# A change to a kernel

A Trainium2 kernel in raw Bass. Each change is traced through the code before it is run; then its result is given, and at the end why.

## The inputs

From the reference program:

~~~python
D_MODEL = 1024
BATCH = 1
SEQ = 256
DEPTH = 2
GRID_W = 64
ROPE_THETA = 10000.0
NORM_EPS = 1e-6
Q_BLOCK = 128
GDN_HEADS = 4
GDN_DK = 128
GDN_DV = 128
GDN_CONV = 5
GDN_CHUNK = 64
DIFF_HEADS = 4
DIFF_DQK = 64
DIFF_DV = 2 * DIFF_DQK
GQA_HEADS = 8
GQA_KV = 2
GQA_DH = 64
N_BRANCH = 3
GDN_W = GDN_HEADS * GDN_DV
DIFF_W = DIFF_HEADS * DIFF_DV
GQA_W = GQA_HEADS * GQA_DH
GDN_QKV = GDN_HEADS * (2 * GDN_DK + GDN_DV)
IN_SIZES = (
    GDN_QKV,
    GDN_W,
    2 * GDN_HEADS,
    2 * GDN_HEADS,
    DIFF_HEADS * 2 * DIFF_DQK,
    DIFF_HEADS * 2 * DIFF_DQK,
    DIFF_W,
    GQA_HEADS * GQA_DH,
    GQA_KV * GQA_DH,
    GQA_KV * GQA_DH,
    N_BRANCH * D_MODEL,
)
IN_COLS = sum(IN_SIZES)
N_GROUPS = 4
EXPERTS_PER_GROUP = 8
N_EXPERTS = N_GROUPS * EXPERTS_PER_GROUP
TOPK = 2
EXPERT_FF = 512
MOE_BLOCK = 256
kernel_name = 'hybrid_gdn_diff_axialgqa_hiermoe_encoder'
~~~

The reference program's inputs, by name, type and shape:

~~~text
x: float32 [1, 256, 1024]
attn_norm_w: float32 [2, 1024]
w_in: float32 [2, 1024, 7440]
gdn_conv_w: float32 [2, 5, 1536]
gdn_a_log: float32 [2, 2, 4]
gdn_dt_bias: float32 [2, 2, 4]
gdn_norm_w: float32 [2, 128]
diff_lambda: float32 [2, 4, 64]
diff_norm_w: float32 [2, 128]
gqa_q_norm_w: float32 [2, 64]
gqa_k_norm_w: float32 [2, 64]
w_branch_a: float32 [2, 512, 1024]
w_branch_b: float32 [2, 512, 1024]
w_branch_c: float32 [2, 512, 1024]
w_out: float32 [2, 1024, 1024]
ffn_norm_w: float32 [2, 1024]
router_group_w: float32 [2, 1024, 4]
router_group_b: float32 [2, 4]
router_expert_w: float32 [2, 1024, 32]
router_expert_b: float32 [2, 32]
expert_w_gate: float32 [2, 32, 1024, 512]
expert_w_up: float32 [2, 32, 1024, 512]
expert_w_down: float32 [2, 32, 512, 1024]
final_norm_w: float32 [1024]
~~~

## The kernel

This version passes the check below. Parts that the changes do not touch are left out, as marked.

~~~python
import concourse.bass as bass
from concourse import mybir
from contextlib import ExitStack
import math
F32 = mybir.dt.float32
F32R = mybir.dt.float32r
BF16 = mybir.dt.bfloat16
I32 = mybir.dt.int32
ALU = mybir.AluOpType
ACT = mybir.ActivationFunctionType
AX = mybir.AxisListType
P = 128
# ... lines 13 to 15 left out
KC = D_MODEL // P
# ... lines 17 to 24 left out
CAP = 32
ROUTER = 8 + 32
ROUNDS = SEQ // CAP
SETS = 3
# ... lines 29 to 34 left out
U_CQ, U_CKV, U_DQ, U_DK, U_DV, U_GQ, U_GK, U_GV, U_Z = range(9)
ORDER = (2, 1, 0)
U_GATE0, U_BRANCH, U_GATE1 = (9, 12, 15), (11, 14, 17), (10, 13, 16)
U_OUT = 18
N_FIXED = 20
K_IDENT, K_ONES, K_UF, K_UB, K_SF, K_SB = (128 * n for n in range(6))
K_FIRST = 768
K_LEVEL = K_FIRST + 2 * 32
K_SAME = K_LEVEL + 2 * (LEVELS - 1) * 64
K_UNIT = K_SAME + HEADS
K_COSD = K_UNIT + 32
K_SIND, K_COSG, K_SING = K_COSD + 128, K_COSD + 256, K_COSD + 384
K_IOTA = K_COSD + 512
K_LAM = K_IOTA + SEQ
K_THR = K_LAM + 4
K_HALF = K_THR + 8
K_INDEX = K_HALF + 16
K_ALL = K_INDEX + 1
def shape_constants():
    import numpy as np
    c = np.zeros((P, K_ALL), np.float32)
    r, j = np.arange(P)[:, None], np.arange(P)[None, :]
    c[:, K_IDENT:K_IDENT + P] = r == j
    c[:, K_ONES:K_ONES + P] = 1
    c[:, K_UF:K_UF + P] = r <= j
    c[:, K_UB:K_UB + P] = r >= j
    c[:, K_SF:K_SF + P] = r < j
    c[:, K_SB:K_SB + P] = r > j
    part, row = np.arange(P) // 32, np.arange(P) % 32
    cols = np.arange(32)
    c[:, K_SAME:K_SAME + HEADS] = part[:, None] == np.arange(HEADS)
    c[:, K_UNIT:K_UNIT + 32] = row[:, None] == cols
    for d in range(2):
        for n in range(LEVELS):
            s = 1 << n
            first = cols[(cols >> n & 1) == d]
            second = (row >> n & 1) != d
            if n == 0:
                pair = (row[:, None] >> 1 == cols >> 1) & ((row & 1) == d)[:, None] & ((cols & 1) != d)
                c[:, K_FIRST + d * 32:K_FIRST + (d + 1) * 32] = -1.0 * pair
            else:
                pair = (row[:, None] // (2 * s) == first // (2 * s)) & second[:, None]
                m = (part[:, None] == np.arange(HEADS))[:, :, None] & pair[:, None, :]
                at = K_LEVEL + (d * (LEVELS - 1) + n - 1) * 64
                c[:, at:at + 64] = m.reshape(P, 64)
    def rope(pos, dim):
        inv = np.float32(1.0) / np.power(np.float32(10000.0), np.arange(0, dim, 2, dtype=np.float32) / np.float32(dim))
        ang = pos.astype(np.float32)[:, None] * inv[None, :].astype(np.float32)
        cos, sin = np.cos(ang), np.sin(ang)
        return np.concatenate([cos, cos], 1), np.concatenate([-sin, sin], 1)
    pos = np.arange(SEQ)
    cd, sd = rope(pos, 64)
    cr, sr = rope(pos // 64, 32)
    cc, sc = rope(pos % 64, 32)
    for at, t in ((K_COSD, cd), (K_SIND, sd), (K_COSG, np.concatenate([cr, cc], 1)), (K_SING, np.concatenate([sr, sc], 1))):
        c[:, at:at + 128] = t.reshape(NT, P, 64).transpose(1, 0, 2).reshape(P, 128)
    c[:, K_IOTA:K_IOTA + SEQ] = np.arange(SEQ)
    for l in range(2):
        init = 0.8 - 0.6 * math.exp(-0.3 * l)
        c[:, K_LAM + 2 * l] = init
        c[:, K_LAM + 2 * l + 1] = 1.0 - init
    c[:, K_THR:K_THR + ROUNDS] = CAP * np.arange(ROUNDS)
    c[:, K_THR] = -1
    c[:, K_HALF:K_HALF + 16] = -0.5
    c[:, K_INDEX] = np.arange(P)
    return c
def encoder_trunk(nc, x, attn_norm_w, w_in, gdn_conv_w, gdn_a_log, gdn_dt_bias, gdn_norm_w, diff_lambda, diff_norm_w,
                  gqa_q_norm_w, gqa_k_norm_w, w_branch_a, w_branch_b, w_branch_c, w_out, ffn_norm_w, router_group_w,
                  router_group_b, router_expert_w, router_expert_b, expert_w_gate, expert_w_up, expert_w_down,
                  final_norm_w, consts, out):
    depth = w_in.shape[0]
    top = ExitStack()
    start_of = {}
    def sb(name, cols, dt=F32):
        start_of[name] = (nc.sbuf_base + 31) // 32 * 32
        return top.enter_context(nc.sbuf_tensor(name, [P, cols], dt))
    def rounded(name, tensor, at, *dims):
        t = nc.alloc_sbuf_tensor_at(name, [P, math.prod(dims)], F32R, offset=start_of[tensor] + 4 * at)
        return view(t, 0, *dims)
    ring = sb("ring", RING * 4096)
    x_sb = sb("x_sb", NT * D_MODEL)
    hT = sb("hT", KC * SEQ)
# ... lines 117 to 122 stand in the diff
    par = sb("par", 1320)
    small = sb("small", 768)
    nbi = sb("nbi", N_EXPERTS, I32)
    ps = [top.enter_context(nc.psum_tensor(f"ps{i}", [P, 512], F32)) for i in range(8)]
    def view(t, at, *dims):
        n = math.prod(dims)
        v = t[:, at:at + n]
        if len(dims) == 1:
            return v
        names = "abcd"[:len(dims)]
        return v.rearrange(f"p ({' '.join(names)}) -> p {' '.join(names)}", **dict(zip(names, dims)))
    ident = cst[:, K_IDENT:K_IDENT + P]
    ones = cst[:, K_ONES:K_ONES + P]
    cum = [cst[:, K_UF:K_UF + P], cst[:, K_UB:K_UB + P]]
    strict = [cst[:, K_SF:K_SF + P], cst[:, K_SB:K_SB + P]]
    def level(direction, n):
        at = K_LEVEL + (direction * (LEVELS - 1) + n - 1) * 64
        return cst[:, at:at + 64].rearrange("p (a n) -> p a n", a=HEADS)
    first = cst[:, K_FIRST:K_FIRST + 64].rearrange("p (d c) -> p d c", d=2)
    same = cst[:, K_SAME:K_SAME + HEADS]
    unit = cst[:, K_UNIT:K_UNIT + 32]
    X = view(x_sb, 0, NT, D_MODEL)
    HT = view(hT, 0, KC, SEQ)
    XN = view(xn, 0, NT, D_MODEL)
    p_at = [0]
    def param(*dims):
        v = view(par, p_at[0], *dims)
        p_at[0] += math.prod(dims)
        return v
    g_ffns = [param(KC), param(KC)]
    columns_in = param(TAPS * 12 + 2 * KC)
    convw, g_attn, g_router = columns_in[:, 0:60], columns_in[:, 60:68], columns_in[:, 68:76]
    dt_bias, a_log = param(8), param(8)
    n_gdn, n_diff = param(1), param(1)
    lamv_flat = param(256)
    lamv = lamv_flat.rearrange("p (a b d) -> p a b d", a=2, b=2)
    qn_w, kn_w = param(64), param(64)
    rw = param(KC, 64)
    rb = param(ROUTER)
    wba = param(KC, 16)
    convrows = param(128)
    assert p_at[0] <= 1320
    s_at = [0]
    def tiny(*dims):
        v = view(small, s_at[0], *dims)
        s_at[0] += math.prod(dims)
        return v
    ss, rstd = tiny(NT), tiny(NT)
    beta, gg = tiny(2, NT, HEADS), tiny(2, NT, HEADS)
    sp_a, sp_b = tiny(2, NT, HEADS), tiny(2, NT, HEADS)
    aexp = tiny(8)
    bar = tiny(NT, 16)
    gc, gtot, egc, kdec = tiny(16), tiny(16), tiny(16), tiny(16)
    lprod, lsum, lexp = tiny(2, 64), tiny(2), tiny(2)
    nlam, ndl = tiny(1), tiny(1)
    hss, hrs = tiny(16), tiny(16)
    qss, qrs = tiny(NT, HEADS), tiny(NT, HEADS)
    mx, nmx, rsum, rinv = tiny(2, 4), tiny(2, 4), tiny(2, 4), tiny(2, 4)
    rl = tiny(2, 2)
    yss, yrs = tiny(16), tiny(16)
    logit = tiny(NT, ROUTER)
    gmax8 = tiny(NT, 8)
    gexp, gsum, gprob, ngm = tiny(NT, 4), tiny(NT), tiny(NT), tiny(NT)
    gother = tiny(NT, N_GROUPS)
    emask, etop = tiny(NT, N_EXPERTS), tiny(NT, 8)
    e1, esum, w01 = tiny(NT), tiny(NT), tiny(NT, 2)
    assert s_at[0] <= 768, s_at[0]
    idx = top.enter_context(nc.sbuf_tensor("idx", [P, NT * 8], mybir.dt.uint32))
    idx3 = idx[:, :].rearrange("p (t k) -> p t k", t=NT)
    exact = top.enter_context(nc.sbuf_tensor("exact", [P, 3 * P], BF16))
    strict_bf, ones_bf = exact[:, 0:P], exact[:, P:2 * P]
    assigned_bf = exact[:, 2 * P:2 * P + NT * N_EXPERTS].rearrange("p (t e) -> p t e", t=NT)
    hot = view(arena, 2880, 5, NT, N_EXPERTS)
    weight, posn, hotw, hot0, hot1 = (hot[:, n] for n in range(5))
    hots = hot[:, 3:5]
    pair_sum = view(arena, 3700, ROUTER)
    XT, routed = view(xn, 0, KC, SEQ), view(arena, 2048, SEQ)
    nbf = view(arena, 3296, N_EXPERTS)
    over = view(arena, 3328, N_EXPERTS, 8)
    jend, jstart = view(arena, 3584, N_EXPERTS), view(arena, 3616, N_EXPERTS)
# ... lines 203 to 258 left out
    xg = view(arena, 576, KC, CAP)
# ... lines 260 to 284 left out
    (m_sel, m_gathered, m_rows, m_turned, m_xg, m_tw, m_selwT, m_gu, m_sg, m_hid, m_hid_turned, m_hidT, m_down, m_y,
     m_end, m_scattered, m_chain, m_jobs, m_jobs_turned) = (
        sem("m_" + n) for n in ("selected", "gathered", "rows_copied", "rows_turned", "xg", "selw_turned", "selwT", "gate_up", "silu",
                                "hidden", "hidden_turned", "hiddenT", "down", "y", "end", "scattered", "chain", "jobs", "jobs_turned"))
    m_gate = sem("m_gate_done")
    HALVED = 3 * ((N_EXPERTS - 1) % SETS) + 2
    m_land_half = sem("expert_landed_second_half")
    m_land = [sem(f"expert_landed{n}") for n in range(3 * SETS + 2)]
# ... lines 293 to 301 left out
    def load_unit(sp, l, u):
# ... lines 303 to 312 left out
        elif u == U_CKV:
            src = w_in[l:l + 1, :, C_CKV:C_CKV + 256].rearrange("o (c p) n -> p (o c) n", c=KC)
            dst = unit8(u)[:, :, 0:256]
        elif u >= U_OUT:
# ... lines 317 to 361 left out
    def load_expert(sp, l, e, n):
# ... lines 363 to 369 left out
        if n == HALVED:
            sp.dma_start(dst[:, :, 0:2], src[:, :, 0:2]).then_inc(m_land[n], 16)
            sp.dma_start(dst[:, :, 2:4], src[:, :, 2:4]).then_inc(m_land_half, 16)
        else:
            sp.dma_start(dst, src).then_inc(m_land[n], 16)
    def load_tenth(sp, l, half):
        w = expert_w_gate.rearrange("l e (p c) f -> (l e) p c f", c=KC)
        src = w[bass.ds(l * N_EXPERTS + SETS, 1)].rearrange("o p c f -> p o c f")
        dst = tenth[:, :].rearrange("p (o c f) -> p o c f", o=1, c=KC)
        part = slice(4 * half, 4 * half + 4)
        sp.dma_start(dst[:, :, part], src[:, :, part]).then_inc(m_land[3 * SETS], 16)
    def load_eleventh(sp, l):
        w = expert_w_up.rearrange("l e (p c) f -> (l e) p c f", c=KC)
        src = w[bass.ds(l * N_EXPERTS + SETS, 1)].rearrange("o p c f -> o p c f")
        sp.dma_start(eleventh[:, :].rearrange("p (o c f) -> p o c f", o=1, c=KC), src).then_inc(m_land[3 * SETS + 1], 16)
# ... lines 385 to 705 left out
    for l in range(depth):
# ... lines 707 to 728 left out
        ended = {u: 8 * n + 7 for n, u in enumerate(streamed)}
        EARLY = 16
        used_at.update({u: (f_used, q + 1) for u, q in ended.items()})
# ... lines 732 to 741 left out
        with nc.Block() as block:
# ... lines 743 to 747 left out
            def _(pe):
# ... lines 749 to 780 left out
                def fill(kind, g, w):
# ... lines 782 to 795 left out
                    elif kind == "tok":
# ... lines 797 to 842 left out
            def _(act):
# ... lines 844 to 861 left out
                def empty(kind, g, w):
# ... lines 863 to 869 left out
                    elif kind == "tok":
# ... lines 871 to 908 left out
            def _(v):
# ... lines 910 to 964 left out
                def weigh(s):
# ... lines 966 to 969 left out
                    elif s >= 2:
# ... lines 971 to 1049 left out
        with nc.Block() as block:
# ... lines 1051 to 1208 left out
            def _(act):
                def early_high(q):
# ... lines 1211 to 1215 left out
                    elif q >= 4:
# ... lines 1217 to 1418 left out
        with nc.Block() as block:
# ... lines 1420 to 1428 left out
            def _(pe):
# ... lines 1430 to 1435 left out
                def product(u):
                    for j in range(8):
                        q = ended[u] - 7 + j
# ... lines 1439 to 1484 left out
            def _(act):
# ... lines 1486 to 1492 left out
                def gates(k, n):
                    act.wait_ge(f_used, ended[(U_GATE0, U_GATE1)[n][k]] + 1)
# ... lines 1495 to 1504 left out
                follows = {first + 1: [(high, 2)], first + 3: [(squares,)], first + 5: [(silu_z,)], first + 7: [(gates, 0, 0)],
                           ended[U_BRANCH[0]] + 3: [(high, 1)], ended[U_GATE0[1]] + 3: [(high, 0)]}
                for k in range(3):
                    for n in range(2):
                        if (k, n) != (0, 0):
                            follows.setdefault(ended[(U_GATE0, U_GATE1)[n][k]] + 3, []).append((gates, k, n))
# ... lines 1511 to 1528 left out
            def _(v):
# ... lines 1530 to 1561 left out
                def merge(k, n):
                    v.wait_ge(f_used, ended[U_BRANCH[k]] + 1 - (4 if n == 0 else 0))
# ... lines 1564 to 1573 left out
                follows = {first + 2: [(low, 2)], first + 4: [(root_b,)], first + 6: [(norm_b,)], first + 8: [(root_a,)], first + 10: [(norm_a,)],
                           first + 12: [(gated_a,)], ended[U_BRANCH[0]] + 4: [(low, 1)], ended[U_GATE0[1]] + 4: [(low, 0)]}
                for k in range(3):
                    follows.setdefault(ended[U_BRANCH[k]] - 1, []).append((merge, k, 0))
                    if k < 2:
                        follows.setdefault(ended[U_BRANCH[k]] + 2, []).append((merge, k, 1))
                for q, (u, j) in enumerate(chunks):
                    if q < first:
                        continue
                    if q > first:
                        v.wait_ge(f_hi, q + 1)
                        v.tensor_tensor(chunk(u, j, low=True), chunk(u, j), high_of(q).bitcast(F32), ALU.subtract).then_inc(f_lo, 1)
                    for f, *args in follows.get(q, []):
                        f(*args)
                for c in range(3):
                    v.wait_ge(f_hi, len(chunks) + c + 1)
                    v.tensor_tensor(w_lo[U_OUT % UNITS][:, c * 512:(c + 1) * 512], unit8(U_OUT)[:, c], o_w_hi[:, c].bitcast(F32),
                                    ALU.subtract).then_inc(f_lo, 1)
                v.wait_ge(f_yh, 4)
                v.tensor_tensor(mergedT_lo[:, 0:2].rearrange("p c t -> p (c t)"), ps[0][:, :],
                                mergedT_hi[:, 0:2].rearrange("p c t -> p (c t)").bitcast(F32), ALU.subtract).then_inc(f_yl, 1)
            @block.gpsimd
            def _(pool):
                pool.tensor_tensor(ysq, yb.rearrange("p t n -> p (t n)"), yb.rearrange("p t n -> p (t n)"), ALU.mult).then_inc(f_sq_b, 1)
                roots(pool, f_asked, f_root, [yrs[:, 0:8], yrs[:, 8:16]])
                cleared(pool, "c_", "d_", "g_", "e_")
        h_t, h_mh, h_ml, h_hi, h_lo, h_used, h_x, h_sq, h_xt, h_xt_act, h_xt_dve, h_xn, h_chain = (
            sem_again("h_" + n, "e_" + old) for n, old in (
                ("turned", "gc"), ("merged_high", "gc_copied"), ("merged_low", "gc_rows"), ("w_high", "kk"), ("w_low", "diff"), ("w_used", "exp"),
                ("residual", "masked"), ("squares", "lt"), ("x_turned", "y"), ("xT_act", "ym"), ("xT_dve", "z"), ("xn", "updated"), ("chain", "chain")))
        h_asked, h_root, h_gain = (sem_again("h_" + n, "e_" + old) for n, old in (("root_asked", "u"), ("root", "v"), ("router_gain", "kd")))
        used_at.update({U_OUT + n: (h_used, KC * (n + 1)) for n in range(2)})
        chunks = [(U_OUT + n, c) for n in range(2) for c in range(KC)]
        h_r, h_rt, h_rs, h_gm, h_ge, h_e1, h_ev, h_a, h_pos, h_nb = (
            sem_again("h_" + n, "e_" + old) for n, old in (
                ("router", "s"), ("router_copied", "s_copied"), ("router_turned", "ks"), ("group_max", "r"), ("group_exp", "o"), ("pair", "small"),
                ("pair_exp", "qk_masked"), ("assigned", "inverse_turned"), ("pos", "dt"), ("jobs_counted", "jobs")))
        def x_half(n):
            return X[:, :, n * 512:(n + 1) * 512]
        bank_a, bank_b, bank_c, bank_d = ps[4:8]
        wd = [expert_slot(3 * k + 2).rearrange("p (c n) -> p c n", c=4) for k in range(SETS)]
        h_kept = sem_again("h_residual_kept", "e_x_spread")
        def gate_up(k):
            pair = ring[:, 3 * k * 4096:(3 * k + 2) * 4096] if k < 2 else view(arena, 3872, 8192)
            return pair.rearrange("p (u c g f) -> p u c g f", u=2, c=KC, g=4)
        def jobs(eng, body, apart=0):
            J = eng.alloc_register(f"jobs{l}")
            eng.reg_mov(J, 1)
            def of_expert(i, k):
                n = eng.value_load(nbi[0:1, bass.ds(i * SETS + k, 1)], min_val=1, max_val=ROUNDS)
                with eng.Fori(0, n) as r:
                    body(eng.snap(J), i, k, r)
                    eng.reg_add(J, J, 1)
            for i in range(apart):
                for k in range(SETS):
                    of_expert(i, k)
            with eng.Fori(apart, N_EXPERTS // SETS) as i:
                for k in range(SETS):
                    of_expert(i, k)
            for k in range(N_EXPERTS % SETS):
                of_expert(N_EXPERTS // SETS, k)
            eng.free_register(J)
        with nc.Block() as block:
            @block.sync
            def _(sp):
                load_expert(sp, l, SETS - 1, RING + 1)
                sp.wait_ge(f_m, 12)
                load_expert(sp, l, SETS - 1, RING)
                sp.wait_ge(h_t, 2)
                load_expert(sp, l, SETS - 1, RING + 2)
                for n in range(3, 5):
                    sp.wait_ge(*used_at[last_unit(n)])
                    load_expert(sp, l, 1, n)
                sp.wait_ge(h_used, 2 * KC)
                load_tenth(sp, l, 1)
                sp.wait_ge(h_xn, NT)
                sp.wait_ge(h_kept, 1)
                load_tenth(sp, l, 0)
                sp.wait_ge(h_nb, 1)
                ended = sp.alloc_register(f"jobs_ended{l}")
                sp.reg_mov(ended, 0)
                def count(i, k):
                    n = sp.value_load(nbi[0:1, bass.ds(i * SETS + k, 1)], min_val=1, max_val=ROUNDS)
                    sp.reg_add(ended, ended, n)
# ... lines 1658 to 1664 stand in the diff
                    sp.wait_ge(m_down, sp.snap(ended))
                    load(i, 3 * k + 2)
                def next_expert(i, n):
                    load_expert(sp, l, (i + 1) * SETS + n // 3, n)
                def next_unit(i, n):
                    if n < UNITS:
                        load_unit(sp, l + 1, n)
                def next_but_one(i, n):
                    load_expert(sp, l, (i + 2) * SETS if n < 2 else (i + 1) * SETS + n // 3, n)
                for k in range(SETS):
                    refill(0, k, next_but_one)
                if l + 1 == depth:
                    sp.dma_start(fw, final_norm_w.rearrange("(o d) -> o d", o=1).broadcast_to([P, D_MODEL])).then_inc(z_w, 16)
                for k in range(SETS):
                    refill(1, k, next_expert, pair=k > 0)
                with sp.Fori(2, N_EXPERTS // SETS - 1) as i:
                    for k in range(SETS):
                        refill(i, k, next_expert)
                for k in range(N_EXPERTS % SETS):
                    refill(N_EXPERTS // SETS - 1, k, next_expert)
                if l + 1 < depth:
                    count(N_EXPERTS // SETS - 1, 2)
                    for k in range(N_EXPERTS % SETS):
                        refill(N_EXPERTS // SETS, k, next_unit)
                sp.free_register(ended)
                if l + 1 < depth:
                    project_sync(sp, l + 1)
                else:
                    for t in range(NT):
                        sp.wait_ge(z_y, t + 1)
                        sp.dma_start(out[0, t * P:(t + 1) * P, :], fin[:, t]).then_inc(z_out, 16)
                    sp.wait_ge(z_out, 16 * NT)
            @block.tensor
            def _(pe):
                def turn_x(n):
                    for t in range(NT):
                        pe.wait_ge(h_x, 2 * n + t + 1)
                        for c in range(4):
                            ins = pe.transpose(ps[2 * n + c // 2][:, (c % 2) * SEQ + t * P:(c % 2) * SEQ + (t + 1) * P],
                                               X[:, t, n * 512 + c * P:n * 512 + (c + 1) * P], ident)
                            if t == NT - 1 and c % 2:
                                ins.then_inc(h_xt, 1)
                def router(n):
                    pe.wait_ge(h_xt_act, n + 1)
                    pe.wait_ge(h_xt_dve, n + 1)
                    for c in range(4 * n, 4 * n + 4):
                        part = slice(64 * (c % 2), 64 * (c % 2) + 64)
                        ins = pe.matmul(ps[4][part, 0:SEQ], rw[:, c], XT[:, c], start=(c < 2), stop=(c >= KC - 2))
                    return ins
                def turn_merged():
                    pe.wait_ge(f_m, 12)
                    for c in range(4, KC):
                        for t in range(NT):
                            ins = pe.transpose(ps[c // 2][:, (c % 2) * SEQ + t * P:(c % 2) * SEQ + (t + 1) * P],
                                               merged[:, t, c * P:(c + 1) * P], ident)
                        if c % 2:
                            ins.then_inc(h_t, 1)
                for q, (u, c) in enumerate(chunks):
                    if q == 3:
                        turn_merged()
                    if c >= 2:
                        pe.wait_ge(h_ml, c // 2)
                    if q >= 3:
                        pe.wait_ge(h_lo, q - 2)
                    w, w_low = o_w_hi[:, q % 3], w_lo[u % UNITS][:, c * 512:(c + 1) * 512]
                    for t in range(NT):
                        bank, tok = ps[4 + 2 * (u - U_OUT) + t][:, :], slice(t * P, (t + 1) * P)
                        pe.matmul(bank, mergedT_hi[:, c, tok], w, start=(c == 0), stop=False)
                        pe.matmul(bank, mergedT_hi[:, c, tok], w_low, start=False, stop=False)
                        ins = pe.matmul(bank, mergedT_lo[:, c, tok], w, start=False, stop=(c == KC - 1))
                    ins.then_inc(h_used, 1)
                    if q == KC + 2:
                        turn_x(0)
                    if q == KC + 4:
                        pe.wait_ge(h_gain, 2)
                        router(0)
                turn_x(1)
                router(1).then_inc(h_r, 1)
                pe.wait_ge(h_rt, 1)
                for t in range(NT):
                    ins = pe.matmul(ps[5][:, 128 + t * ROUTER:128 + (t + 1) * ROUTER], routed[:, t * P:(t + 1) * P], pair_sum, start=True, stop=True)
                ins.then_inc(h_rs, 1)
                def residual(q):
                    return pe.matmul(ps[q][:, :].rearrange("p (t n) -> p t n", t=NT), ident, X[:, :, q * 256:(q + 1) * 256], start=True, stop=True)
                for q in range(3):
                    residual(q)
                pe.wait_ge(h_a, 1)
                pe.matmul(ps[5][:, 0:32], strict_bf, assigned_bf[:, 0], start=True, stop=True)
                pe.matmul(ps[5][:, 32:64], strict_bf, assigned_bf[:, 1], start=True, stop=False)
                pe.matmul(ps[5][:, 32:64], ones_bf, assigned_bf[:, 0], start=False, stop=True)
                pe.matmul(ps[5][:, 64:96], ones_bf, assigned_bf[:, 0], start=True, stop=False)
                pe.matmul(ps[5][:, 64:96], ones_bf, assigned_bf[:, 1], start=False, stop=True).then_inc(h_pos, 1)
                def gather(J):
                    pe.wait_ge(m_sel, J)
                    for t in range(NT):
                        for g in range(4):
                            ins = pe.matmul(bank_a[32 * g:32 * g + 32, 0:256], sel[:, t], XN[:, t, g * 256:(g + 1) * 256],
                                            start=(t == 0), stop=(t == NT - 1))
                    ins.then_inc(m_gathered, 1)
                def turn(J):
                    pe.wait_ge(m_rows, J)
                    for h in range(2):
                        ins = pe.transpose(bank_a[:, 256 + h * P:256 + (h + 1) * P], rows[:, h * P:(h + 1) * P], ident)
                    ins.then_inc(m_turned, 1)
                def scatter():
                    for t in range(NT):
                        for q in range(4):
                            part = slice(32 * q, 32 * q + 32)
                            ins = pe.matmul(ps[q][:, t * 256:(t + 1) * 256], selwT[part, t], ymoe[part],
                                            start=False, stop=True, skip_group_check=True)
                    return ins
                def job(J, i, k, r):
# ... lines 1777 to 1798 stand in the diff
                    pe.wait_ge(m_hid, J)
                    for c in range(4):
                        for g in range(4):
                            part = slice(32 * g, 32 * g + 32)
                            ins = pe.matmul(bank_c[part, c * CAP:(c + 1) * CAP], hid[:, c * 32:(c + 1) * 32], ident[:, part], start=True, stop=True)
                    ins.then_inc(m_hid_turned, 1)
                    turn(pe.snap(J + 1))
                    pe.wait_ge(m_hidT, J)
                    for t in range(NT):
                        ins = pe.transpose(bank_c[:, 256 + t * P:256 + (t + 1) * P], selw[:, t].rearrange("p g s -> p (g s)"), ident)
                    ins.then_inc(m_tw, 1)
                    pe.wait_ge(m_land[3 * k + 2], landing)
                    for c in range(4):
                        if c == 2 and 3 * k + 2 == HALVED:
                            pe.wait_ge(m_land_half, landing)
                        for q in range(4):
                            ins = pe.matmul(bank_d[32 * q:32 * q + 32, 0:256], hidT[:, c], wd[k][:, c, q * 256:(q + 1) * 256],
                                            start=(c == 0), stop=(c == 3))
                    ins.then_inc(m_down, 1)
                pe.wait_ge(h_xn, NT)
                gather(1)
                residual(3).then_inc(h_kept, 1)
                turn(1)
                pe.matmul(ps[6][:, 0:SEQ], ident, XN[:, 0, 0:SEQ], start=True, stop=True)
                pe.wait_ge(m_jobs, 1)
                for n in range(2):
                    ins = pe.transpose(bank_c[0:1, 256 + n * P:256 + (n + 1) * P], jf[:, n:n + 1], ident)
                ins.then_inc(m_jobs_turned, 1)
                jobs(pe, job, apart=2)
                pe.wait_ge(m_end, 2)
                scatter().then_inc(m_scattered, 1)
                if l + 1 < depth:
                    project_tensor(pe, l + 1)
            @block.scalar
            def _(act):
                def xT_out(n):
                    act.wait_ge(h_xt, 2 * n + 2)
                    act.activation(XT[:, 4 * n + 2:4 * n + 4].rearrange("p c t -> p (c t)"), ps[2 * n + 1][:, :], ACT.Copy).then_inc(h_xt_act, 1)
                for q, (u, c) in enumerate(chunks):
                    if q < 3:
                        continue
                    if q == 5:
                        for n in (2, 3):
                            act.wait_ge(h_t, n - 1)
                            act.activation(mergedT_hi[:, 2 * n:2 * n + 2].rearrange("p c t -> p (c t)"), ps[n][:, :], ACT.Copy).then_inc(h_mh, 1)
                    if c == 0:
                        unit_landed(act, l, u)
                    act.wait_ge(h_used, q - 2)
                    act.activation(o_w_hi[:, q % 3], unit8(u)[:, c], ACT.Copy).then_inc(h_hi, 1)
                    if q == KC + 5:
                        xT_out(0)
                act.wait_ge(h_x, 3)
                act.activation(junk[:, 0], X[:, 0], ACT.Square, accum_out=ss[:, 0:1]).then_inc(h_sq, 1)
                xT_out(1)
                act.wait_ge(h_r, 1)
                act.activation(routed, ps[4][:, 0:SEQ], ACT.Copy).then_inc(h_rt, 1)
                act.wait_ge(h_root, 1)
                act.wait_ge(h_x, 4)
                for t in range(NT):
                    act.activation(XN[:, t].rearrange("p (c f) -> p c f", c=KC), X[:, t].rearrange("p (f c) -> p c f", c=KC), ACT.Copy,
                                   scale=rstd[:, t:t + 1]).then_inc(h_xn, 1)
                act.wait_ge(h_gm, 1)
                for t in range(NT):
                    ins = act.activation(gexp[:, t], logit[:, t, 0:4], ACT.Exp, bias=ngm[:, t:t + 1], accum_out=gsum[:, t:t + 1])
                ins.then_inc(h_ge, 1)
                act.wait_ge(h_e1, 1)
                act.activation(e1, e1, ACT.Exp).then_inc(h_ev, 1)
                def job(J, i, k, r):
                    act.wait_ge(m_gu, J)
                    act.activation(sg, bank_b[:, 0:P], ACT.Silu).then_inc(m_sg, 1)
                    act.wait_ge(m_hid_turned, J)
                    act.activation(hidT.rearrange("p c s -> p (c s)"), bank_c[:, 0:P], ACT.Copy).then_inc(m_hidT, 1)
                    act.wait_ge(m_down, J)
                    act.activation(ymoe, bank_d[:, 0:256], ACT.Copy).then_inc(m_y, 1)
                act.wait_ge(h_nb, 1)
                jobs(act, job)
                act.drain().then_inc(m_end, 1)
                act.wait_ge(m_scattered, 1)
                for q in (0, 2):
                    act.activation(X[:, :, q * 256:(q + 1) * 256], ps[q][:, :].rearrange("p (t n) -> p t n", t=NT), ACT.Copy).then_inc(m_x, 1)
# ... lines 1879 to 1884 left out
            def _(v):
# ... lines 1886 to 1955 left out
                def rows_out(J):
                    v.wait_ge(m_gathered, J)
                    v.tensor_copy(rows, bank_a[:, 0:256]).then_inc(m_rows, 1)
                def gained(J):
                    v.wait_ge(m_turned, J)
                    v.tensor_tensor(xg.rearrange("p (g h) s -> p h g s", h=2), bank_a[:, 256:512].rearrange("p (h g s) -> p h g s", h=2, g=4),
# ... lines 1962 to 1998 left out
                def select_job(J):
                    e_next = v.value_load(jobtab[0:1, 0, bass.ds(J, 1)], min_val=0, max_val=N_EXPERTS - 1)
                    r_next = v.value_load(jobtab[0:1, 1, bass.ds(J, 1)], min_val=0, max_val=ROUNDS - 1)
                    select(e_next, r_next)
                select_job(1)
                def job(J, i, k, r):
                    e = i * SETS + k
# ... lines 2006 to 2008 left out
                    rows_out(v.snap(J + 1))
                    v.wait_ge(m_sg, J)
                    v.tensor_tensor(hid.rearrange("p (c f) -> p f c", c=4), bank_b[:, P:2 * P].rearrange("p (f c) -> p f c", c=4),
                                    sg.rearrange("p (f c) -> p f c", c=4), ALU.mult).then_inc(m_hid, 1)
                    gained(v.snap(J + 1))
                    select_job(v.snap(J + 1))
                    v.wait_ge(m_tw, J)
# ... lines 2016 to 2070 left out
~~~

## The check

Each version is built for the chip and then run in the instruction-level simulator with its race detector on. The run must end, and the outputs must be finite and agree with the reference within bounds. A version can fail by a data race, a semaphore race, a deadlock, NaN or inf, wrong values, a read of memory that it has not written, or a refusal by the build. The simulator fills memory that was never written with NaN and refuses most reads of bytes that still belong to an earlier tile.

## Change 1, to the kernel above

~~~diff
--- before.py
+++ after.py
@@ -117,6 +117,8 @@
     assert start_of["hT"] == start_of["x_sb"] + 4 * NT * D_MODEL
     tenth = nc.alloc_sbuf_tensor_at("tenth_slot", [P, 4096], F32, offset=start_of["x_sb"])
     eleventh = sb("eleventh_slot", 4096)
+    assert start_of["eleventh_slot"] == start_of["x_sb"] + 4 * 4096
+    spare_pair = nc.alloc_sbuf_tensor_at("spare_pair", [P, 2 * 4096], F32, offset=start_of["x_sb"])
     xn = sb("xn", NT * D_MODEL)
     cst = sb("cst", K_ALL)
     arena = sb("arena", 16160)
@@ -1658,7 +1660,7 @@
                 def refill(i, k, load, pair=True):
                     count(i, k)
                     if pair:
-                        sp.wait_ge(m_gate, sp.snap(ended))
+                        sp.wait_ge(m_gate if isinstance(i, int) and (i, k) == (0, 0) else m_gu, sp.snap(ended))
                         load(i, 3 * k)
                         sp.wait_ge(m_gu, sp.snap(ended))
                         load(i, 3 * k + 1)
@@ -1777,22 +1779,28 @@
                     pe.wait_ge(m_xg, J)
                     landing = i * 16 + 16 if isinstance(i, int) else pe.snap(i * 16 + 16)
                     w = gate_up(k)
-                    spare = [t[:, :].rearrange("p (c g f) -> p c g f", c=KC, g=4) for t in (tenth, eleventh)]
-                    for u in range(2):
-                        from_spare = k == 0 and isinstance(i, int) and i == 1
-                        if from_spare:
-                            pe.wait_ge(m_land[3 * SETS + u], (32, 16)[u])
-                        elif k == 0:
-                            pe.wait_ge(m_land[u], max(i * 16, 16) if isinstance(i, int) else pe.snap(i * 16))
+                    if k == 0 and isinstance(i, int) and i == 0:
+                        for u in range(2):
+                            pe.wait_ge(m_land[u], 16)
+                            for c in range(KC):
+                                for g in range(4):
+                                    ins = pe.matmul(bank_b[32 * g:32 * g + 32, u * P:(u + 1) * P], xg[:, c], w[:, u, c, g],
+                                                    start=(c == 0), stop=(c == KC - 1))
+                            ins.then_inc((m_gate, m_gu)[u], 1)
+                    else:
+                        if k == 0 and isinstance(i, int) and i == 1:
+                            w = spare_pair[:, :].rearrange("p (u c g f) -> p u c g f", u=2, c=KC, g=4)
+                            pe.wait_ge(m_land[3 * SETS], 32)
+                            pe.wait_ge(m_land[3 * SETS + 1], 16)
                         else:
-                            pe.wait_ge(m_land[3 * k + u], landing)
+                            for u in range(2):
+                                pe.wait_ge(m_land[3 * k + u], pe.snap(i * 16) if k == 0 else landing)
                         for c in range(KC):
                             for g in range(4):
-                                ins = pe.matmul(bank_b[32 * g:32 * g + 32, u * P:(u + 1) * P], xg[:, c], spare[u][:, c, g] if from_spare else w[:, u, c, g],
+                                ins = pe.matmul(bank_b[32 * g:32 * g + 32, 0:2 * P].rearrange("p (u f) -> p u f", u=2), xg[:, c], w[:, :, c, g],
                                                 start=(c == 0), stop=(c == KC - 1))
-                        ins.then_inc((m_gate, m_gu)[u], 1)
-                        if u == (1 if isinstance(i, int) and i == 0 and k == 0 else 0):
-                            gather(pe.snap(J + 1))
+                        ins.then_inc(m_gu, 1)
+                    gather(pe.snap(J + 1))
                     pe.wait_ge(m_selwT, J)
                     pe.wait_ge(m_y, J)
                     scatter()
~~~

### Trace

1. The hunks, in order.
- Hunk 1: asserts that `eleventh_slot` starts 4·4096 bytes after `x_sb`, and adds alias `spare_pair` (8192 F32 columns) from `x_sb`.
- Hunk 2: in `refill`, the first wait of a pair is on `m_gate` only for (i, k) = (0, 0), otherwise on `m_gu`.
- Hunk 3a: job of (0, 0) keeps two 128-column groups in `bank_b`, incrementing `m_gate`, then `m_gu`.
- Hunk 3b: every other job waits for both landings and runs one 256-column group, incrementing only `m_gu`. For (1, 0), `w` is a view of `spare_pair`.
- Hunk 3c: `gather(J+1)` always follows both products.

2. Does the assert hold? `x_sb` has NT·D_MODEL = 2·1024 = 2048 columns, 8192 bytes. `hT` has 8·256 = 2048 columns, also 8192 bytes, and the existing assert puts it directly behind. `eleventh_slot` is the next `sb` call; `tenth` is placed by offset. The base is a multiple of 32 and 16384 is too, so the start is x_sb + 16384 = 4·4096. `spare_pair` covers 32768 bytes, which is `x_sb`, `hT` and the 16384 bytes of `eleventh_slot`. It ends before `xn` and adds no space.

3. Who writes `spare_pair` before its read? Half u = 0 is columns 0:4096, the bytes of `tenth`, loaded by two `load_tenth` DMAs of 16 each on `m_land[9]`. Half u = 1 is `eleventh_slot`, loaded by `load_eleventh` on `m_land[10]`. The reader waits for 32 and 16, the full counts. Both fetch expert `SETS` = 3, which is i = 1, k = 0. Layout: both destinations are c-major with 512 columns, and the view splits them as c = 8, g = 4, f = 128, with u stepping 4096. The gate lands in u = 0 and up in u = 1. The call of `load_eleventh` is left out; its completion is covered by the wait on 16.

4. Is the 256-column matmul legal? The moving operand `w[:, :, c, g]` is [128, 2, 128], u step 4096 elements, f step 1. The output `bank_b[32g:32g+32, 0:256]` seen as (u f) is 256 fp32, 1024 bytes, inside one 2 KiB bank and one quadrant. The Trainium skill's tensor engine page caps the moving operand at 512 columns. The partition comes from dim 0 only, and the 4096 step fits 16 bits. The stationary `xg[:, c]` is [128, 32], matching 32 output partitions. For k = 2, `view(arena, 3872, 8192)` gives the same u step.

5. Are accumulation flags right? In the joined group c = 0 has start and c = 7 has stop. Four g groups are open at once, each in its own quadrant. The Trainium skill's PSUM page says the clear covers bank × written quadrants, so they do not disturb each other. In job (0, 0), u = 1's start clears bits of u = 0 columns that are finished; the data stays and nothing accumulates there again. Each u = 1 column receives the same eight products in the same c order as before.

6. Does anyone still need the up half, or read `bank_b`, while PE writes it? ACT reads 0:128 after `act.wait_ge(m_gu, J)`, and the one `m_gu` increment is on the last matmul; matmuls complete in program order. DVE reads 128:256 after `m_sg`. The next job's write of columns 0:256 comes after PE passed `m_hid` at J, which DVE raises after reading, and that follows the Silu. Both directions are ordered.

7. Does the moved `gather` starve anybody? It formerly stood between the halves. It waits for `m_sel` at J+1, raised by `select_job` in DVE's preceding job (or by `select_job(2)`, run in job 1, for J = 1). In DVE's job 1, `rows_out(2)` precedes `select_job(2)`; `rows_out(2)` waits for `m_gathered` 2, which needs `m_sel` 2. That would be a circle if `select_job` made its own J's selection.

8. Correction to step 7: `select_job` indexes `jobtab` with J, whose contents are set in left-out lines. `select_job(1)` is called before the loop, after the initial selection that serves `gather(1)`, so it supplies the selection of job 2, and `select_job(J + 1)` that of J + 2. Then `gather(2)` has its `m_sel` before job 1 begins. In either reading, DVE's order is not altered, and PE's order is now the one that (0, 0) already used: gate, up, gather, `m_selwT`. `m_gu` now comes earlier relative to `m_sel`, so ACT is never held longer by the gather. No new wait edge is added from gather to anything before it except the up landing.

9. Can that landing wait close a cycle? Gather J+1 now waits for the up weights of J. Where `refill` loads them, the load by SP waits for `m_gu` of an earlier job, reached before that earlier gather. SP also waits `m_down` of earlier experts before later loads; those come from earlier PE jobs, which need DVE and ACT work for their own J, the selection and rows J+1, and their own landings. Their gather has been issued before. No wait on the current gather appears in SP's printed loads.

10. `bank_a` and `xg`: gather J+1 overwrites `bank_a[:, 0:256]` after `m_xg` J, so `rows_out(J)` and `gained(J)` are finished. `gained(J+1)` rewrites `xg` only after `m_turned` J+1, raised behind all `xg` matmuls. Ordered.

11. `m_gate` by numbers. Expert 0 with n rounds raises it to n. SP's `count(0, 0)` makes `ended` = n and the wait is met after the last round's gate half; slot 0 is free. Slot 1 waits `m_gu` n. For (0, 1), `ended` = n0+n1 and `m_gu` reaches it, while `m_gate` stays at n0 and nobody printed waits for more. Both halves are read before `m_gu`, so the two loads are safe. Left-out lines may name `m_gate` (its clear, the three DVE lines in `job`); they are not judged.

12. Landings of slot 0: i = 0 waits 16. `next_but_one` loads expert 6, to 32. i = 1 uses the spares, and `pair=k > 0` leaves the slots alone. i = 2 waits 32, i = 3 waits 48, i = 9 waits 144, i = 10 waits 160. Slots of k = 1, 2 use i·16+16: 16 at i = 0, 32 at i = 1. Equal to the loads made.

13. Is every operand of `snap` a runtime value? The tail `of_expert(10, 0)` has Python int i = 10 and k = 0, so it reaches `pe.snap(160)`, where the old line took `max(i * 16, 16)` as a plain int. No printed passing line snaps a plain int. The Trainium skill does not say whether that is refused. As a value, 160 is the right threshold. This stays an open, small build risk.

14. Reuse of `X` after the spares: ACT writes X after `m_scattered`, which follows every PE job, so reads of `spare_pair` at (1, 0) are over.

15. Weighing: no certain fault is found. The riskiest new access is the read of `spare_pair`, closed by `pe.wait_ge(m_land[3 * SETS], 32)` and the wait for 16 beside it. The remaining doubt is the constant given to `snap`, then the unseen uses of `m_gate`. The version is expected to pass.

Verdict before the run: it passes the check (chance of passing: 80 in 100).

### Result

The version read memory that it had not written, or went out of bounds.

~~~text
RuntimeError: Attempt to read data for sbuf tensor spare_pair_50 (id: 11) accessed memory that's potentially conflicting with
  - tenth_slot_49 (line 118, 
~~~

## Trying a fix

The message refuses a read through `spare_pair` of bytes that belong to `tenth_slot`, the tensor allocated at line 118; it is cut after that number. `load_tenth` writes both halves through `tenth`, 16384 bytes from `x_sb`. At (1, 0) the new line `w = spare_pair[:, :].rearrange(...)` makes PE read those bytes as columns 0:4096 of another tensor, which nothing has written. Step 3 checked addresses and landings, not which tensor wrote. Columns 4096:8192 have the same slip: `load_eleventh` writes them through `eleventh`. The repair has to make writer and reader name one tensor. Loading both through `spare_pair` keeps the joined product; reading through the two old names would split it again. The other pairs keep the `ring` and `arena` names already read before the change.

~~~diff
--- before.py
+++ after.py
@@ -378,5 +378,5 @@
         w = expert_w_gate.rearrange("l e (p c) f -> (l e) p c f", c=KC)
         src = w[bass.ds(l * N_EXPERTS + SETS, 1)].rearrange("o p c f -> p o c f")
-        dst = tenth[:, :].rearrange("p (o c f) -> p o c f", o=1, c=KC)
+        dst = spare_pair[:, 0:4096].rearrange("p (o c f) -> p o c f", o=1, c=KC)
         part = slice(4 * half, 4 * half + 4)
         sp.dma_start(dst[:, :, part], src[:, :, part]).then_inc(m_land[3 * SETS], 16)
@@ -384,5 +384,5 @@
         w = expert_w_up.rearrange("l e (p c) f -> (l e) p c f", c=KC)
         src = w[bass.ds(l * N_EXPERTS + SETS, 1)].rearrange("o p c f -> o p c f")
-        sp.dma_start(eleventh[:, :].rearrange("p (o c f) -> p o c f", o=1, c=KC), src).then_inc(m_land[3 * SETS + 1], 16)
+        sp.dma_start(spare_pair[:, 4096:8192].rearrange("p (o c f) -> p o c f", o=1, c=KC), src).then_inc(m_land[3 * SETS + 1], 16)
     def chain(eng, s):
         count = [0]
~~~

All 8192 columns are now written and read as `spare_pair`, at the same addresses, with the same waits for 32 and 16, and no space is added. `X` and `hT` were already overlaid by `tenth` half by half, so the wider alias should behave alike. The build got past `pe.snap(160)`. What remains is a left-out use of `tenth` or `eleventh`, or a later fault that this stop hid; both look small. Chance of passing: 85 in 100.

The patched version passed the check.

The pass confirms that the pair may be read once `load_tenth` and `load_eleventh` write under the reader's name; the two edits were not tried apart, the message as printed names only `tenth_slot`, and the patched version was not run on a chip. Addresses, transfers and waits are those of the failing version, so the patch quiets the check and orders nothing anew. The joined product stays whole. `tenth` keeps its allocation without a printed use.

## Why change 1 failed

The deciding rule is that bytes belong to the tensor through which they were last written, and most reads of them through another tensor, this matmul's among them, are refused. It rests on the stated check and the runs. Before the change the `spare` list read under the DMAs' own names. A chip sees addresses only, and the waits for 32 and 16 are the full DMA counts after which, by the Trainium skill's DMA page, the data has landed.

The trace in hindsight. Step 3 went wrong. It asked "Who writes `spare_pair` before its read?" and answered with bytes: "Half u = 0 is columns 0:4096, the bytes of `tenth`". It proved address, layout and semaphore counts, and assumed that these suffice. The check's words "refuses most reads of bytes that still belong to an earlier tile" and the unchanged destinations of the two load functions were both in view.

Step 15 called this read the riskiest access and closed it with waits, which order accesses but do not change the owner of bytes.

Step 7 was also wrong to say that `select_job(2)`, run in job 1, serves `gather(2)`: it runs after `rows_out(2)`, which already needs that gather. Step 8 corrected this with `select_job(1)`, called before the loop; the slip has no part in the failure.

Step 13 left `pe.snap(160)` open as a build risk. The patched version keeps that line and passes, so it is no fault. The assert in step 2 and the landing counts in step 12, 160 for the tail included, hold on recount.

To carry over. When a change adds a second tensor over bytes that a DMA or an engine already fills through another and moves a read to it, check that the last writes before the read go through that same tensor, not merely to the same bytes; correct waits do not satisfy this simulator's ownership check.
